# A change to a kernel

A Trainium2 kernel in raw Bass. Each change is traced through the code before it is run; then its result is given, and at the end why.

## The inputs

From the reference program:

~~~python
D_MODEL = 1024
BATCH = 1
SEQ = 1024
DEPTH = 1
DEC_BATCH = 8
DEC_SEQ = 8
PAST_LEN = 8192
PAGE_SIZE = 128
BRANCH_W = D_MODEL // 2
S5_W = BRANCH_W
S5_GROUP = 16
S5_GROUPS = S5_W // S5_GROUP
S5_STATE = 64
S5_DT_MIN = 1e-3
S5_DT_MAX = 1e-1
RWKV_W = BRANCH_W
RWKV_HEAD = 64
RWKV_HEADS = RWKV_W // RWKV_HEAD
DECAY_RANK = 64
ICLR_RANK = 64
GN_EPS = 64e-5
POOL_W = BRANCH_W
POOL_WINDOWS = (2, 4, 8, 16)
POOL_GROUPS = len(POOL_WINDOWS)
POOL_GW = POOL_W // POOL_GROUPS
POOL_BUF = max(POOL_WINDOWS) - 1
N_BRANCH = 3
RWKV_SHIFT_W = 3 * RWKV_W + DECAY_RANK + ICLR_RANK
IN_SIZES = (S5_W, S5_W, RWKV_SHIFT_W, RWKV_W, POOL_W, POOL_W, N_BRANCH * D_MODEL)
IN_W = sum(IN_SIZES)
IN_SPLITS = tuple(int(o) for o in np.cumsum(IN_SIZES)[:-1])
RWKV_SPLITS = tuple(int(o) for o in np.cumsum((RWKV_W, RWKV_W, RWKV_W, DECAY_RANK)))
NORM_EPS = 1e-6
kernel_name = "hybrid_s5_rwkv7_pool_gated_decoder_step"
~~~

The reference program's inputs, by name, type and shape:

~~~text
x_prompt: float32 [1, 1024, 1024]
x_sample: float32 [8, 8, 1024]
state_s5_re: float32 [1, 8, 32, 64]
state_s5_im: float32 [1, 8, 32, 64]
state_rwkv: float32 [1, 8, 8, 64, 64]
state_shift: float32 [1, 8, 1664]
state_pool: float32 [1, 8, 15, 512]
norm_pre: float32 [1, 1024]
norm_post: float32 [1, 1024]
w_in: float32 [1, 1024, 7296]
s5_lam_re: float32 [1, 32, 64]
s5_lam_im: float32 [1, 32, 64]
s5_log_dt: float32 [1, 32]
s5_b_re: float32 [1, 32, 64, 16]
s5_b_im: float32 [1, 32, 64, 16]
s5_c_re: float32 [1, 32, 16, 64]
s5_c_im: float32 [1, 32, 16, 64]
s5_d: float32 [1, 512]
s5_w_glu: float32 [1, 512, 512]
rwkv_mu: float32 [1, 1664]
rwkv_w0: float32 [1, 512]
rwkv_w_w2: float32 [1, 64, 512]
rwkv_a0: float32 [1, 512]
rwkv_w_a2: float32 [1, 64, 512]
rwkv_k_k: float32 [1, 512]
rwkv_k_a: float32 [1, 512]
rwkv_r_k: float32 [1, 8, 64]
rwkv_gn_w: float32 [1, 512]
rwkv_gn_b: float32 [1, 512]
pool_w: float32 [1, 4, 128, 128]
pool_scale: float32 [1, 512]
w_up_s5: float32 [1, 512, 1024]
w_up_rwkv: float32 [1, 512, 1024]
w_up_pool: float32 [1, 512, 1024]
w_o: float32 [1, 1024, 1024]
~~~

## The kernel

This version passes the check below. Parts that the changes do not touch are left out, as marked.

~~~python
from contextlib import ExitStack
import numpy as np
import concourse.bass as bass
from concourse import mybir
ALU = mybir.AluOpType
ACT = mybir.ActivationFunctionType
AX = mybir.AxisListType
F32 = mybir.dt.float32
F32R = mybir.dt.float32r
P = 128
D = 1024
KT = D // P
SEQ = 1024
NB, NS = 8, 8
NT = SEQ + NB * NS
W = 512
WB = W // P
H, HD = 8, 64
C = 64
RB = 13
G, GC = 32, 16
L5 = 8
J5 = NT // L5
JP = SEQ // L5
# ... lines 25 to 46 left out
class Chain:
    def __init__(self, eng, sem, base=0):
        self.eng, self.sem, self.base, self.n = eng, sem, base, 0
    def after(self, ins):
        ins.then_inc(self.sem, 1)
        self.n += 1
    def wait(self, back=0):
        self.eng.wait_ge(self.sem, self.base + (self.n - back))
# ... lines 55 to 57 left out
def phase_start(nc, io, e):
    with nc.semaphore("ident_made") as made, nc.semaphore("eps_made") as eps, nc.Block() as block:
# ... lines 60 to 67 left out
        def _(pool):
            pool.memset(e.ident, 0.0).then_inc(made, 1)
            pool.wait_ge(made, 1)
            pool.affine_select(out=e.ident, in_=e.ident, compare_op=ALU.not_equal, fill=1.0, base=0, pattern=[[-1, P]],
                               channel_multiplier=1).then_inc(made, 1)
# ... lines 73 to 78 left out
class Setup:
    def __init__(self, nc, io, e, ctx):
        sem = lambda n: nc.alloc_semaphore(name=n)
        self.io, self.e = io, e
        self.rows = ctx.enter_context(nc.sbuf_tensor("vec_rows", [NVEC, P], F32))
# ... lines 84 to 86 left out
        self.loaded, self.masks, self.flipped, self.made = sem("setup_loaded"), sem("setup_masks"), sem("setup_flipped"), sem("setup_made")
# ... lines 88 to 92 left out
        for name, (at, k) in VAT.items():
# ... lines 94 to 97 left out
    def gpsimd(self, pool, lo):
        e, masks = self.e, self.masks
        ch = Chain(pool, masks)
        def select(out, base, pattern, mult, fill=0.0, op=ALU.is_ge):
            ch.wait()
            ch.after(pool.affine_select(out=out, in_=out, compare_op=op, fill=fill, base=base,
                                        pattern=pattern, channel_multiplier=mult))
# ... lines 105 to 112 left out
        for h0 in (0, C):
            select(e.eye2[h0:h0 + C, :], 0, [[-1, C]], 1, 1.0, ALU.not_equal)
# ... lines 115 to 123 left out
        for h0 in (0, C):
            select(e.up_strict[h0:h0 + C, :], -1, [[1, C]], -1)
            select(e.up_incl[h0:h0 + C, :], 0, [[1, C]], -1)
            select(e.pair_st[h0:h0 + C, :].rearrange("p (q h) -> p q h", h=2)[:, :, 1], 0, [[-2, C // 2]], 1, -1.0, ALU.not_equal)
# ... lines 128 to 149 left out
    def vector(self, dve):
        e, ps, ps2, flipped, made = self.e, self.ps, self.ps2, self.flipped, self.made
        ch = Chain(dve, made)
# ... lines 153 to 156 left out
        at = VAT["k_a"][0]
        ch.after(dve.tensor_scalar(e.one_minus_ka[:, :], e.vec[:, at:at + 4], -1.0, 1.0, ALU.mult, ALU.add))
        ch.wait()
def phase_norm(nc, io, e):
    with ExitStack() as ctx:
        sem = lambda n: nc.alloc_semaphore(name=n)
        sb = lambda n, s, d=F32: ctx.enter_context(nc.sbuf_tensor(n, s, d))
# ... lines 164 to 168 left out
        sq_done, root_done, rs_done, xn_done, flipped, hi_done, lo_done = [sem(n) for n in (
# ... lines 170 to 293 left out
        at = 0
# ... lines 295 to 309 left out
class MakeParams:
    LOADS = 17
    def __init__(self, nc, io, ctx, room_a, room_b, room_c):
        sem = lambda n: ctx.enter_context(nc.semaphore(n))
        sb = lambda n, s, d=F32: ctx.enter_context(nc.sbuf_tensor(n, s, d))
# ... lines 315 to 317 left out
        at = 2 * G * GC
# ... lines 319 to 327 left out
        self.loaded, self.flipped, self.taken, self.angle, self.sines, self.chain, self.made = [sem("par_" + n) for n in (
            "loaded", "flipped", "taken", "angle", "sines", "chain", "made")]
    def sync(self, sp):
# ... lines 331 to 333 left out
        for half in range(2):
            hs = slice(HD * half, HD * half + HD)
# ... lines 336 to 365 left out
    def vector(self, dve):
        ch = Chain(dve, self.chain)
        tt, ts = dve.tensor_tensor, dve.tensor_scalar
# ... lines 369 to 414 left out
            ch.wait()
            ch.after(tt(wv[:, 0, q + 1, :], u1, u2, ALU.subtract))
            op(ts(wv[:, 1, q + 1, :], u3, 2.0, None, ALU.mult))
            if q >= 2:
                a, b = wv[:, 0, q + 1, :], wv[:, 1, q + 1, :]
                ch.after(tt(u1, a, a, ALU.mult))
                op(tt(u2, b, b, ALU.mult))
                op(tt(u3, u1, u2, ALU.add))
                op(ts(u3, u3, -0.5, 1.5, ALU.mult, ALU.add))
                ch.after(tt(a, a, u3, ALU.mult))
                op(tt(b, b, u3, ALU.mult))
        op(tt(m2, mag, mag, ALU.mult))
        op(tt(m2, m2, m2, ALU.mult))
        op(tt(v.mag8, m2, m2, ALU.mult))
        ch.after(dve.memset(pw[:, 0, 0, :], 1.0))
        ch.after(dve.memset(pw[:, 1, 0, :], 0.0))
        ch.after(dve.tensor_copy(pw[:, 0, 1, :], ar))
        op(dve.tensor_copy(pw[:, 1, 1, :], ai))
        t3 = lambda k, m: tmp[:, k * 256:k * 256 + m * G].rearrange("p (s g) -> p s g", s=m)
        m = 1
        while m < L:
            w = [pw[:, z, m:m + 1, :].to_broadcast((P, m, G)) for z in range(2)]
            x, y = pw[:, 0, 1:m + 1, :], pw[:, 1, 1:m + 1, :]
            for z, (a, b, o) in enumerate(((0, 1, ALU.subtract), (1, 0, ALU.add))):
                ch.after(tt(t3(0, m), x, w[a], ALU.mult))
                op(tt(t3(1, m), y, w[b], ALU.mult))
                op(tt(pw[:, z, m + 1:2 * m + 1, :], t3(0, m), t3(1, m), o))
            m *= 2
        ch.after(tt(u1, lr, lr, ALU.mult))
        op(tt(u2, li, li, ALU.mult))
        op(tt(den, u1, u2, ALU.add))
        ch.after(dve.reciprocal(den, den))
        op(ts(ar, ar, -1.0, None, ALU.add))
        for dst, (x, y, o) in ((cor, (lr, li, ALU.add)), (coi, (li, lr, ALU.subtract))):
            a_, b_ = (ar, ai)
            ch.after(tt(u1, a_ if o == ALU.add else b_, lr, ALU.mult))
            op(tt(u2, b_ if o == ALU.add else a_, li, ALU.mult))
            op(tt(u3, u1, u2, o))
            op(tt(dst, u3, den, ALU.mult))
        op(ts(braw[0:HD, 1], braw[0:HD, 1], -1.0, None, ALU.mult))
        gb = lambda x: x.rearrange("p (g o) -> p g o", o=1).to_broadcast((P, G, GC))
        ta, tb = (tmp[:, k * 512:(k + 1) * 512].rearrange("p (g c) -> p g c", g=G) for k in range(2))
        for z, o in enumerate((ALU.add, ALU.subtract)):
            ch.after(tt(ta, braw[:, z], gb(cor), ALU.mult))
            op(tt(tb, braw[:, 1 - z], gb(coi), ALU.mult))
            op(tt(bt[:, z], ta, tb, o))
        dve.sem_inc(self.made, 1)
FIRST_S5 = 14
PER_BATCH = 12
GB = G // WB
SUBS = [(0, 3), (3, 6), (6, 8)]
def later(b):
    return 1 if b < WB - 1 else 0
def phase_project(nc, io, e):
    blocks, R = FIRST_BLOCKS, RW
    n_it, L = len(blocks) // R, L5
    units = len(UNITS)
    with ExitStack() as ctx:
        sem = lambda n: nc.alloc_semaphore(name=n)
        sb = lambda n, s, d=F32: ctx.enter_context(nc.sbuf_tensor(n, s, d))
        wst, whi, wlo, w_loaded, hi_done, lo_done = e.wst, e.whi, e.wlo, e.w_loaded, e.w_hi, e.w_lo
        out, ps = e.proj_out, e.proj_ps
        Q = [ctx.enter_context(nc.psum_tensor(f"s5_ps{i}", [P, 512], F32)) for i in range(5)]
        stored = [sem(f"p_stored{i}") for i in range(R)]
        mm_done, ev_done, zero = e.p_mm, e.p_ev, sem("p_zero")
        es_flat, rot_flat, gsc_flat = e.s5_rooms
        es = es_flat[:, :].rearrange("p (z g n) -> p z g n", z=2, g=GB)
        rot = rot_flat[:, :].rearrange("p (z g j) -> p z g j", z=2, g=GB)
        gsc = gsc_flat[:, :].rearrange("p (g j) -> p g j", g=GB)
        par = e.par
        par.ps, par.c_ps = Q[0:2], Q[2:4]
        v = par.v
        dtab, toep = sb("s5_dtab", [P, GB, L + 1, GC]), sb("s5_toep", [P, GB, P])
        ebuf_flat = sb("s5_ebuf", [P, GB * L * GC])
        ebuf = ebuf_flat[:, :].rearrange("p (g s c) -> p g s c", g=GB, s=L)
        kt = ebuf_flat[0:GC, :].rearrange("p (g n) -> p g n", g=GB)
        rtmp = sb("rot_tmp", [P, 2, GB, JP // 2])
        u5, hprev, ycut = sb("s5_u", [P, GB, J5]), sb("s5_hprev", [P, GB, J5]), sb("s5_ycut", [P, GB, J5])
        xs, fin = sb("s5_x_sample", [P, G, NB]), sb("s5_fin", [P, G])
        ta_flat, t_b = sb("s5_ta", [P, 3 * 3 * JP]), sb("s5_tb", [P, 2, 3, JP])
# ... lines 495 to 508 stand in the diff
        def sub(b, k):
            a, z = SUBS[k]
            return slice(a, z), z - a, 3 * b + k
        with nc.Block() as block:
            @block.sync
            def _(sp):
                def store(n):
                    sp.wait_ge(ev_done, LAST_UNIT[n] + 1)
                    if n < WB:
                        sp.dma_start(e.u5_scr[:, n], out[:, n % R, 1:1 + NT].rearrange("p (s j) -> p s j", s=L)).then_inc(stored[n % R], 16)
                    else:
                        sp.dma_start(e.scratch[blocks[n]], out[:, n % R, :]).then_inc(stored[n % R], 16)
                def store_last():
                    n, cut = len(blocks) - 1, 1 + CH[2][0]
                    for a, z, units_done in ((0, cut, units - 1), (cut, NT + 1, units)):
                        sp.wait_ge(ev_done, units_done)
                        sp.dma_start(e.scratch[blocks[n], :, a:z], out[:, n % R, a:z]).then_inc(stored[n % R], 16)
                def load_u5(b):
                    sp.wait_ge(stored[b % R], 16 * (b // R + 1))
                    if b:
                        sp.wait_ge(y_mm, 3 * b)
                    for s in range(L):
                        sp.dma_start(u5[GC * s:GC * s + GC, :, :], e.u5_scr.rearrange("(q c) b s j -> s c b q j", c=GC)[s][:, b]).then_inc(u5_loaded, 16)
                def load_toep(b):
                    sp.wait_ge(skip_in, 2 * (b + 1))
                    sp.wait_ge(toep_zeroed, 1)
                    for s in range(L):
                        sp.dma_start(toep[GC * s:GC * s + GC, :, GC * s:P], kt[:, :, 0:P - GC * s]).then_inc(toep_loaded, 16)
                def store_y(b):
                    sp.wait_ge(y_sb, 3 * (b + 1))
                    for t in range(L):
                        sp.dma_start(e.y5_scr.rearrange("(q c) b t j -> t c b q j", c=GC)[t][:, b], ycut[GC * t:GC * t + GC, :, :]).then_inc(y_st, 16)
                sp.dma_start(skip[:, :], io["s5_d"][0].rearrange("(g c) -> c g", c=GC), allow_slow_non_contiguous=True).then_inc(skip_loaded, 16)
                for n in range(len(blocks) + R):
                    if R <= n < len(blocks) + AHEAD:
                        sp.wait_ge(lo_done, n - R + 1)
                        load_w(sp, io, e, n)
                    if R <= n < len(blocks) + R - 1:
                        store(n - R)
                    if n >= 6 and n % 4 == 2 and (n - 6) // 4 < WB:
                        load_u5((n - 6) // 4)
                    if n >= 8 and n % 4 == 0 and (n - 8) // 4 < WB:
                        load_toep((n - 8) // 4)
                    if n >= 10 and n % 4 == 2 and (n - 10) // 4 < WB:
                        store_y((n - 10) // 4)
                store_last()
                for r in range(R):
                    sp.wait_ge(stored[r], 16 * n_it if r < R - 1 else 16 * (n_it + 1))
                sp.wait_ge(y_st, 16 * WB * L)
                sp.wait_ge(out_st, 64)
            @block.gpsimd
            def _(pool):
                ch = Chain(pool, ptab)
# ... lines 562 to 573 stand in the diff
                        pool.wait_ge(par.made, 1)
                        if b:
                            pool.wait_ge(hdone, 3 * b)
                        ch.after(pool.memset(rot[:, 0, :, 0:1], 1.0))
                        ch.after(pool.memset(rot[:, 1, :, 0:1], 0.0))
                    for q in range(first, last):
                        m = 1 << q
                        for z, (a, c, op) in enumerate(((0, 1, ALU.subtract), (1, 0, ALU.add))):
                            ta, tb = rtmp[:, 0, :, 0:m], rtmp[:, 1, :, 0:m]
                            ch.wait()
                            ch.after(pool.tensor_tensor(ta, rot[:, 0, :, 0:m], gb(v.wv[:, a, 3 + q, gr], m), ALU.mult))
                            ch.after(pool.tensor_tensor(tb, rot[:, 1, :, 0:m], gb(v.wv[:, c, 3 + q, gr], m), ALU.mult))
                            ch.wait()
                            ch.after(pool.tensor_tensor(rot[:, z, :, m:2 * m], ta, tb, op))
                    if last == 7:
                        ch.wait()
                        pool.sem_inc(rot_made, 1)
                def rotate_back(b):
                    for k in range(len(SUBS)):
                        gr, n, at = sub(b, k)
                        pool.wait_ge(scan, GB * b + gr.stop)
                        if at >= 2:
                            pool.wait_ge(hdone, at - 1)
                        pool.tensor_tensor(t_a[:, 1 + at % 2, 0:n, :], gsc[:, gr, :], rot[:, 0, gr, :], ALU.mult).then_inc(back, 1)
                for n in range(R, len(blocks) + 2):
                    if n < len(blocks) + AHEAD:
                        pool.wait_ge(hi_done, n + 1)
                        pool.tensor_tensor(wlo[n % R], wst[n % R], whi[n % R].bitcast(F32), ALU.subtract).then_inc(lo_done, 1)
                    b, at = divmod(n - 6, WB)
                    if n >= 6 and b < WB:
                        if at == 0:
                            rotations(b, 0, 5)
                        if at == 1:
# ... lines 607 to 619 stand in the diff
                    tq = tq_all[:, :].rearrange("p (s g c) -> p s g c", s=3, g=GB)
                    for s0 in range(0, count, 3):
                        some = range(s0, min(s0 + 3, count))
                        for s in some:
                            pb = [gb(v.pw[:, z, power(s), gr], GC) for z in range(2)]
                            ch.after(tt(dst[:, :, s, :], x[:, 0, gr], pb[0], ALU.mult))
                            ch.after(tt(tq[:, s - s0], x[:, 1, gr], pb[1], ALU.mult))
                        ch.wait()
                        for s in some:
                            ch.after(tt(dst[:, :, s, :], dst[:, :, s, :], tq[:, s - s0], o))
                        ch.wait()
                def tables(b):
                    gr = groups(b)
                    if b:
                        dve.wait_ge(toep_loaded, 16 * L * b)
                    table(ebuf, v.bt, gr, lambda s: L - 1 - s, L, ALU.add)
                    dve.sem_inc(etab, 1)
                    if b:
                        dve.wait_ge(y_mm, 3 * b)
                    table(dtab, v.cst, gr, lambda s: s, L + 1, ALU.subtract)
                    dve.sem_inc(dtab_made, 1)
                    if b == 0:
                        dve.wait_ge(skip_loaded, 16)
                    tt(skip_diag[:, :, :], e.ident[0:GC, 0:GC].rearrange("p (o c) -> p o c", o=1).to_broadcast((GC, GB, GC)),
                       skip[:, gr].rearrange("p (g o) -> p g o", o=1).to_broadcast((GC, GB, GC)), ALU.mult).then_inc(skip_in, 1)
                    dve.memset(hprev[:, :, 0:1], 0.0).then_inc(hz, 1)
                    dve.tensor_copy(hprev[:, :, JP:J5].rearrange("p g b -> p b g"), v.h0[:, 0, :, gr]).then_inc(hz, 1)
                    dve.wait_ge(k_sb, 2 * (b + 1))
                    dve.wait_ge(skip_in, 2 * b + 1)
                    tt(kt[:, :, 0:GC], kt[:, :, 0:GC], skip_diag[:, :, :], ALU.add).then_inc(skip_in, 1)
# ... lines 650 to 659 stand in the diff
                    ch.after(tt(hprev[:, gr, 1:JP], ta[:, 0:n, 0:JP - 1], t_b[:, 1, 0:n, 0:JP - 1], ALU.add))
                    ch.wait()
                    dve.sem_inc(hdone, 1)
                def forward(b, k):
                    gr, n, at = sub(b, k)
                    dve.wait_ge(x_mm, at + 1)
                    x, ix = (Q[z][:, 0:n * J5].rearrange("p (g j) -> p g j", g=n) for z in range(2))
                    ch.after(tt(t_a[:, 0, 0:n, :], x[:, :, 0:JP], rot[:, 0, gr, :], ALU.mult))
                    ch.after(tt(t_b[:, 0, 0:n, :], ix[:, :, 0:JP], rot[:, 1, gr, :], ALU.mult))
                    ch.after(dve.tensor_copy(xs[:, GB * b + gr.start:GB * b + gr.stop, :], x[:, :, JP:J5]))
                    ch.wait()
                    dve.sem_inc(x_used, 1)
                    ch.after(tt(t_a[:, 0, 0:n, :], t_a[:, 0, 0:n, :], t_b[:, 0, 0:n, :], ALU.subtract))
                    ch.wait()
                    for q, g in enumerate(range(gr.start, gr.stop)):
                        dve.tensor_tensor_scan(gsc[:, g, :], v.mag8[:, GB * b + g:GB * b + g + 1].to_broadcast((P, JP)), t_a[:, 0, q, :], 0.0,
                                               ALU.mult, ALU.add).then_inc(scan, 1)
                    dve.wait_ge(scan, GB * b + gr.stop)
                for b in range(WB):
                    tables(b)
                    for k in range(len(SUBS)):
                        forward(b, k)
                        if k:
                            rotate_back(b, k - 1)
                    rotate_back(b, len(SUBS) - 1)
                ab = [v.pw[:, z, L:L + 1, :].to_broadcast((P, NB, G)) for z in range(2)]
                ch.after(tt(fa, v.h0[:, 0], ab[0], ALU.mult))
                ch.after(tt(fb, v.h0[:, 1], ab[1], ALU.mult))
                ch.wait()
                ch.after(tt(fa, fa, fb, ALU.add))
                ch.wait()
                ch.after(tt(snew, fa, xs[:, :, :].rearrange("p g b -> p b g"), ALU.add))
                ch.wait()
                dve.sem_inc(fins, 2)
            @block.tensor
            def _(pe):
                def project(u):
                    n, c = UNITS[u]
                    at, w = CH[c]
                    if c == 0:
                        pe.wait_ge(lo_done, n + 1)
                    pe.wait_ge(ev_done, u - 2)
                    for k in range(KT):
                        mm = split_mm(pe, ps[u % R][:, 0:w], whi[n % R][:, k], wlo[n % R][:, k], e.h_hi[:, k, at:at + w],
                                      e.h_lo[:, k, at:at + w], k == 0, k == KT - 1)
                    mm.then_inc(mm_done, 1)
                def flip(b, h):
                    if h:
                        pe.wait_ge(es_sb, 2 * b + 1)
                    elif b:
                        pe.wait_ge(k_sb, 2 * b)
                    pe.wait_ge(etab, b + 1)
                    for g in range(4):
                        mm = pe.transpose(Q[4][:, g * P:(g + 1) * P], ebuf[:, 4 * h + g, :, :].rearrange("p s c -> p (s c)"), e.ident)
                    mm.then_inc(eflip, 1)
                def kernels(b, h):
                    if h:
                        pe.wait_ge(k_sb, 2 * b + 1)
                    else:
                        pe.wait_ge(es_sb, 2 * b + 2)
                    pe.wait_ge(dtab_made, b + 1)
                    for g in range(4):
                        mm = pe.matmul(Q[4][0:GC, g * P:(g + 1) * P], v.bt[:, 0, GB * b + 4 * h + g, :],
                                       dtab[:, 4 * h + g, 0:L, :].rearrange("p t c -> p (t c)"), start=True, stop=True)
                    mm.then_inc(kmm, 1)
                def inputs(b, k):
                    gr, n, at = sub(b, k)
                    if k == 0:
                        pe.wait_ge(u5_loaded, 16 * L * (b + 1))
                        pe.wait_ge(es2_sb, 4 * (b + 1))
                        if b == 0:
                            pe.wait_ge(par.taken, 4)
                    if at:
                        pe.wait_ge(x_used, at)
                    for z in range(2):
# ... lines 735 to 748 stand in the diff
                        pe.wait_ge(toep_loaded, 16 * L * (b + 1))
                        pe.wait_ge(hz, 2 * (b + 1))
                    if at:
                        pe.wait_ge(y_sb, at)
                    pe.wait_ge(hdone, at + 1)
                    for q, g in enumerate(range(gr.start, gr.stop)):
                        o = Q[3][:, q * J5:(q + 1) * J5]
                        pe.matmul(o, toep[:, g, :], u5[:, g, :], start=True, stop=False)
                        mm = pe.matmul(o, dtab[:, g, 1:L + 1, :].rearrange("p t c -> p (t c)"), hprev[:, g, :], start=False, stop=True)
                    mm.then_inc(y_mm, 1)
                def s5(b, at):
                    if at in (3, 4):
                        flip(b, at - 3)
                    if at in (5, 6):
# ... lines 763 to 770 stand in the diff
                        outputs(b - 1, 2)
                def final_states():
                    pe.wait_ge(fins, 2)
                    pe.transpose(Q[0][0:G, 0:P], fin[:, :], e.ident).then_inc(finflip, 1)
                    for q in range(2):
                        mm = pe.transpose(Q[1][:, q * P:(q + 1) * P], snew[:, 4 * q:4 * q + 4, :].rearrange("p b g -> p (b g)"), e.ident)
                    mm.then_inc(finflip, 1)
                for u in range(R, units):
                    if u == units - 1:
                        final_states()
                    project(u)
                    if u == R:
                        par.tensor(pe, e)
                    if u >= FIRST_S5:
                        s5(*divmod(u - FIRST_S5, PER_BATCH))
            @block.scalar
            def _(act):
                def split(n):
                    act.wait_ge(w_loaded[n % R], 16 * (n // R + 1))
                    act.activation(whi[n % R], wst[n % R], ACT.Copy).then_inc(hi_done, 1)
                def take(u):
                    n, c = UNITS[u]
                    at, w = CH[c]
                    if c == 0:
                        act.wait_ge(stored[n % R], 16 * (n // R))
                    act.wait_ge(mm_done, u + 1)
                    if n < WB:
                        act.activation(chunked(out[:, n % R, 1:1 + NT], at, w), by_time(ps[u % R][:, 0:w]), ACT.Copy).then_inc(ev_done, 1)
                    else:
                        act.activation(out[:, n % R, 1 + at:1 + at + w], ps[u % R][:, 0:w], ACT.Copy).then_inc(ev_done, 1)
                def take_es(b, h):
                    r = slice(4 * h, 4 * h + 4)
                    act.wait_ge(eflip, 2 * b + h + 1)
                    if h == 0 and b:
                        act.wait_ge(x_mm, 3 * b)
                    act.activation(es[:, 0, r, :], Q[4][:, :].rearrange("p (g n) -> p g n", g=4), ACT.Copy).then_inc(es_sb, 1)
                    act.wait_ge(es_sb, 2 * b + h + 1)
                    act.activation(es[:, 1, r, 0:HD], es[:, 0, r, HD:P], ACT.Copy, scale=-1.0).then_inc(es2_sb, 1)
                    act.activation(es[:, 1, r, HD:P], es[:, 0, r, 0:HD], ACT.Copy).then_inc(es2_sb, 1)
# ... lines 810 to 815 stand in the diff
                        act.wait_ge(y_st, 16 * L * b)
                    act.wait_ge(y_mm, at + 1)
                    act.activation(ycut[:, gr, :], Q[3][:, 0:n * J5].rearrange("p (g j) -> p g j", g=n), ACT.Copy).then_inc(y_sb, 1)
                def s5(b, at):
                    if at in (3, 4):
# ... lines 821 to 826 stand in the diff
                        take_y(b - 1, 2)
                act.wait_ge(zero, R)
                for u in range(R, units):
                    if u == units - 1:
                        act.wait_ge(finflip, 2)
                        act.activation(fin_rows[:, :], Q[0][0:G, 0:P], ACT.Copy).then_inc(fin_sb, 1)
                        act.activation(s_rows[:, :, :], Q[1][:, 0:2 * P].rearrange("p (q n) -> p q n", q=2), ACT.Copy).then_inc(fin_sb, 1)
                        act.wait_ge(fin_sb, 2)
                        for z, name in enumerate(("re", "im")):
                            zs = slice(HD * z, HD * z + HD)
                            act.dma_start(e.outs["p_s5_" + name][0, 0], fin_rows[:, zs]).then_inc(out_st, 16)
                            act.dma_start(e.outs["s_s5_" + name][0].rearrange("b g n -> (b g) n").rearrange("(q p) n -> p q n", p=P), s_rows[:, :, zs]).then_inc(out_st, 16)
                    take(u)
                    if u == 6:
                        par.scalar(act)
                    if u >= FIRST_S5:
                        s5(*divmod(u - FIRST_S5, PER_BATCH))
                    if u in LAST_UNIT and LAST_UNIT.index(u) + R < len(blocks) + AHEAD:
                        split(LAST_UNIT.index(u) + R)
FILL_BLOCKS = ([B_S5Z + b for b in range(4)] + [B_RWZ + b for b in range(4)] + [B_PLZ + b for b in range(4)]
               + [B_GATE + b for b in range(24)])
PIECES = 4
BEFORE = {"turn": 5, "A": 8, "T": 10, "X0": 12, "XT0": 14, "X1": 16, "XT1": 18, "X2": 20, "XT2": 22, "X3": 24, "XT3": 26,
          "X4": 28, "XT4": 28, "Z0": 30, "W0": 30, "S0": 32, "Z1": 33, "W1": 33, "S1": 35, "O": 36, "lora": 37, "ssq": 40,
          "ON": 42, "end": 48}
BEFORE_SAMPLE = {"turn": 8, "A": 16, "T": 24}
HEAD = {"lora": 12, "ssq": 20, "end": 24}
N_FILL = len(FILL_BLOCKS)
N_PIECES = N_FILL * 3 * PIECES
N_UNITS = N_FILL * 3
GLU0 = N_UNITS
UP0 = N_UNITS + 3 * WB
def pieces(i, stage_name):
    at = HEAD["end"] + i * BEFORE["end"]
    if i < TILES:
        return at + BEFORE[stage_name]
    return min(N_PIECES, at + BEFORE_SAMPLE.get(stage_name, N_PIECES))
UP_WEIGHTS = ("w_up_s5", "w_up_rwkv", "w_up_pool")
UPS = [(br, m, c) for br in range(3) for m in range(KT) for c in range(3)]
N_UP = len(UPS)
PAIR = 6
POOL_AT = (8, 10, 13, 14)
XY = 4
OUT_AT = 2 * KT
PROD = [((1, 2), 0), ((3, 5), 0), ((3, 5), 1), ((4, 0), 0)]
XB, TXB, XTB = (1, 2), (3, 5), (4, 0)
class Tile:
    def __init__(self, e, i, prompt):
        self.i, self.prompt = i, prompt
        self.T = P if prompt else NB * NS
        self.halves = (0, 1) if prompt else (0,)
        self.turned = slice(0, P) if prompt else slice(C, P)
        self.levels = 5 if prompt else 2
        self.strict = e.up_strict if prompt else e.s_strict
        self.incl = e.up_incl if prompt else e.s_incl
        self.keep = e.keep_p if prompt else e.keep_s
        self.step = C if prompt else NS
    def fv(self, t):
        return t[:, 0:4 * self.T].rearrange("p (b t) -> p b t", b=4)
def phase_rwkv(nc, io, e):
    with ExitStack() as ctx:
        sem = lambda n: nc.alloc_semaphore(name=n)
        sb = lambda n, s, d=F32: ctx.enter_context(nc.sbuf_tensor(n, s, d))
        wst, whi, wlo, stage = e.fw, e.fw_hi, e.fw_lo, sb("f_out", [P, 3, CH[0][1]])
        fps = [ctx.enter_context(nc.psum_tensor(f"f_ps{i}", [P, 512], F32)) for i in range(2)]
        fw_loaded = [sem(f"fw_loaded{i}") for i in range(2)]
        f_stored = [sem(f"f_stored{i}") for i in range(3)]
        fw_hi, fw_lo, f_mm, f_free = sem("fw_hi"), sem("fw_lo"), sem("f_mm"), sem("f_bank_free")
        tiles = ExitStack()
        sb = lambda n, s, d=F32: tiles.enter_context(nc.sbuf_tensor(n, s, d))
        raw, feats = sb("raw", [P, RB, P + 1]), sb("beta_kappa_rho", [P, 3, 4 * P])
        pm_all = sb("pm", [P, 2 * RB * P + 3 * P])
        pms = [pm_all[:, n * RB * P:(n + 1) * RB * P].rearrange("p (r t) -> p r t", t=P) for n in range(2)]
        fm = lambda n: sb(n, [P, 4 * P])[:, :]
        tw = sb("tw", [64, P])
        sg, av, cs, pr, pi, kk0, sq, nr, kk, kf, bonus, y_tile = (fm(n) for n in (
            "sg", "a_bC", "cs", "decay_prod", "decay_inv", "kk0_b", "sq_alpha", "norm_kC", "kk", "kf_gsq", "rk_bonus", "y_tile"))
        bb, bC, kC, alpha, bt = kk0, av, nr, sq, bonus
        beta, kappa, rho = (feats[:, n] for n in range(3))
        heads3 = lambda n: sb(n, [P, H, HD])[:, :, :]
# ... lines 907 to 914 left out
        gsq, on = kf.rearrange("p (h k) -> p h k", h=H), xm
# ... lines 916 to 924 left out
        sb = lambda n, s, d=F32: ctx.enter_context(nc.sbuf_tensor(n, s, d))
# ... lines 926 to 955 left out
        (y5_loaded, w5_loaded, z5_loaded, gelu, u_made, out5, hi5, lo5, r_prod, r_hi, r_lo, gated, summed, m_hi, m_lo,
         t_loaded, flip_old, flip, tails, taken, stored, p_ready, p_chain, p_mm, p_out, p_hi, p_lo) = [sem("e_" + n) for n in (
             "y5_loaded", "w5_loaded", "z5_loaded", "gelu", "u_made", "out5", "hi5", "lo5", "r_prod", "r_hi", "r_lo", "gated", "summed",
             "m_hi", "m_lo", "t_loaded", "flip_old", "flip", "tails", "taken", "stored", "p_ready", "p_chain", "p_mm", "p_out", "p_hi", "p_lo")]
        (wo_split, wo_made, gp_loaded, o_mm, o_sq, o_s1_done, o_root_done, o_rs, o_normed, o_summed) = [sem("o_" + n) for n in (
            "w_hi", "w_lo", "g_loaded", "mm", "sq", "s1_done", "root_done", "rs", "normed", "summed")]
        wo_loaded = [sem(f"o_w_loaded{i}") for i in range(2)]
        xr_loaded, yo_stored = [sem(f"o_x_loaded{i}") for i in range(XY)], [sem(f"o_y_stored{i}") for i in range(XY)]
        out_tiles = [(t * P, P if t < TILES else NB * NS) for t in range(TILES + 1)]
        yz_loaded = [sem(f"e_yz_loaded{i}") for i in range(2)]
        g_loaded = [sem(f"e_g_loaded{i}") for i in range(3)]
        ux_loaded = [sem(f"e_ux_loaded{i}") for i in range(2)]
# ... lines 968 to 970 left out
        Q = [ctx.enter_context(nc.psum_tensor(f"q{i}", [P, 512], F32)) for i in range(6)]
        ev = {n: sem("r_" + n) for n in (
            "raw_loaded", "pm", "shift", "tanh", "lora_mm", "gates", "sq", "ssq_mm", "floor", "root", "cs", "decay", "kf", "feat",
            "bonus", "turned", "turned_sb", "prod_mm", "t_init", "tm_mm", "tm_sb", "prod_sb", "abm", "abm0", "x_mm", "x_sb",
            "tx_mm", "tmn", "xt_mm", "ttn", "y_mm", "y_sb", "z0_mm", "w_sb", "tw_mm", "nz_sb", "s1_mm", "s_sb", "o0_mm",
# ... lines 976 to 997 left out
        with nc.Block() as block:
# ... lines 999 to 1142 left out
            def _(act):
# ... lines 1144 to 1185 left out
                def body(t):
# ... lines 1187 to 1206 left out
                    evacuate("turn")
                    for q, bank in enumerate((4, 5, 0)):
                        act.wait_ge(ev["turned"], i * 3 + (q + 1))
                        if t.prompt:
                            d, rows = (vt, bCt, kCt)[q], slice(0, P)
                        else:
                            d, rows = (vz, kCs, kCs)[q], (slice(0, T), slice(T, P), slice(0, T))[q]
# ... lines 1214 to 1218 left out
                    for n in range(t.levels):
                        evacuate(f"X{n}")
                        for q in range(2):
                            act.wait_ge(ev["x_mm"], level_at(t, n, q))
                            act.activation(xm[t.turned, 4 * q:4 * q + 4], q4(XB[q])[t.turned], ACT.Copy).then_inc(ev["x_sb"], 1)
                    act.wait_ge(ev["y_mm"], i + 1)
                    act.activation(yk[t.turned], Q[3][t.turned, :].rearrange("p (h k) -> p h k", h=H), ACT.Copy).then_inc(ev["y_sb"], 1)
# ... lines 1226 to 1229 left out
                    for c in t.halves:
                        evacuate(f"W{c}")
                        rows = slice(C * c, C * c + C) if t.prompt else slice(T, P)
                        tw_ = Q[3][:, :].rearrange("p (h k) -> p h k", h=H)
                        if t.prompt:
                            act.wait_ge(ev["tw_mm"], i * 2 + (c + 1))
                            other = slice(C * (1 - c), C * (1 - c) + C)
# ... lines 1237 to 1412 left out
            def _(dve):
                ch_sem = sem("r_vec_chain")
                ch = Chain(dve, ch_sem)
                tt = dve.tensor_tensor
                def shift(t, part):
# ... lines 1418 to 1428 left out
                    elif part < 3:
                        rs = (slice(0, 7), slice(7, RB))[part - 1]
# ... lines 1431 to 1480 left out
                def body(t):
# ... lines 1482 to 1495 left out
                    rows, rs = slice(0, T), t.turned
# ... lines 1497 to 1504 left out
                    for n, (dst, m) in enumerate(((ak, t.strict), (rk, t.incl), (rb, t.incl)), 1):
                        to = rows
                        if n == 3 and not t.prompt:
                            dst, to = rk, slice(T, P)
                        dve.wait_ge(ev["prod_mm"], i * 4 + (3, 3, 4)[n - 1])
                        ch.after(tt(half(dst[to], 0), prod(n, 0, to), mb(m, to), ALU.mult))
                        tt(half(dst[to], 1), prod(n, 1, to), mb(m, to), ALU.mult).then_inc(ev["prod_sb"], 1)
# ... lines 1512 to 1515 left out
                    for n in range(t.levels):
                        for q in range(2):
                            hs = slice(4 * q, 4 * q + 4)
# ... lines 1519 to 1523 left out
                    for c in t.halves:
                        dve.wait_ge(ev["y_sb"], i + 1)
                        if t.prompt:
                            rc = slice(C * (1 - c), C * (1 - c) + C)
# ... lines 1528 to 1637 left out
                pch = Chain(dve, p_chain)
# ... lines 1639 to 1701 left out
                def out_rows(t):
# ... lines 1703 to 1710 left out
                    for h in range(2):
                        d = slice(512 * h, 512 * h + 512)
# ... lines 1713 to 1783 left out
            def _(pe):
                mm_ = pe.matmul
                one = dict(start=True, stop=True)
                def sample_state():
# ... lines 1788 to 1793 left out
                    for r, bank in enumerate((0, 3, 4, 5)):
                        for q in range(8):
                            for par in (0, 1):
                                h0 = slice(HD * par, HD * par + HD)
# ... lines 1798 to 1865 left out
                def out_mm(t, h, k):
                    at, n = out_tiles[t]
                    d = slice(512 * h, 512 * h + 512)
# ... lines 1869 to 1933 left out
                def body(t):
                    i, fv, T = t.i, t.fv, t.T
                    def fill(stage_name):
# ... lines 1937 to 1940 left out
                    fill("turn")
                    if not t.prompt:
                        pe.wait_ge(ev["s0_sb"], 4)
                    for q, (bank, src) in enumerate(((4, None), (5, bC), (0, kC))):
                        if q == 1:
                            fill("A")
# ... lines 1947 to 1955 left out
                    for n, (l, r_) in enumerate(((beta, alpha), (kappa, alpha), (kappa, rho), (beta, rho))):
# ... lines 1957 to 1959 left out
                        def product(to, z):
                            for b in range(4):
                                for c in t.halves:
                                    for par in (0, 1):
                                        h0 = slice(HD * par, HD * par + HD)
                                        mm = mm_(Q[banks[par]][C * to[c]:C * to[c] + C, (4 * z + b) * C:(4 * z + b + 1) * C], fv(l)[h0, b, C * c:C * c + C],
# ... lines 1966 to 1970 left out
                    fill("T")
                    pe.wait_ge(ev["t_init"], i + 1)
                    for q in range(2):
                        for h in range(4 * q, 4 * q + 4):
                            for c in t.halves:
                                hc, ho = (slice(C * k, C * k + C) for k in (1 - c, c))
                                mm = mm_(Q[XB[q]][ho, (h % 4) * C:(h % 4 + 1) * C], tt_[hc, h, :], e.ident[hc, hc], **one)
                        mm.then_inc(ev["tm_mm"], 1)
                    for n in range(t.levels):
                        fill(f"X{n}")
# ... lines 1981 to 1985 left out
                        for q in range(2):
# ... lines 1987 to 1993 left out
                            mm.then_inc(ev["x_mm"], 1)
                        if n == 0:
                            pe.wait_ge(ev["prod_sb"], i * 3 + 3)
                        if last:
# ... lines 1998 to 2002 left out
                            mm.then_inc(ev["y_mm"], 1)
                        fill(f"XT{n}")
# ... lines 2005 to 2017 left out
                    def by_state(c, co, l, s, banks):
                        for b in range(4):
                            for par in (0, 1):
                                h0 = slice(HD * par, HD * par + HD)
                                mm = mm_(Q[banks[par]][C * co:C * co + C, b * HD:(b + 1) * HD], fv(l)[h0, b, C * c:C * c + C], s[h0, b, :], **one)
                        return mm
                    def to_state(c, l, r, fresh):
                        for b in range(4):
                            for par in (0, 1):
                                h, rows = 2 * b + par, slice(C * c, C * c + C)
# ... lines 2028 to 2030 left out
                    if t.prompt:
                        for c in t.halves:
                            fill(f"Z{c}")
                            s = (s_a, s_b)[c]
                            if c == 0:
# ... lines 2036 to 2040 left out
                                pe.wait_ge(ev["y_sb"], i + 1)
# ... lines 2042 to 2048 left out
                            fill(f"W{c}")
# ... lines 2050 to 2053 left out
                            fill(f"S{c}")
                            pe.wait_ge(ev["nz_sb"], i * 2 + (c + 1))
                            to_state(c, bCt, nz, False).then_inc(ev["s1_mm"], 1)
                        fill("O")
# ... lines 2058 to 2066 left out
                        fill("lora")
                        lora(after)
                        fill("ssq")
                        norms(after)
                    else:
                        fill("Z0")
# ... lines 2073 to 2075 left out
                        for b in range(4):
                            for x in range(NB):
                                for par in (0, 1):
                                    h0 = slice(HD * par, HD * par + HD)
# ... lines 2080 to 2084 left out
                        for z, bank in enumerate((2, 4)):
                            for b in range(4):
                                of = zo[:, z, b * NB:(b + 1) * NB, :].rearrange("p q s -> p (q s)")
                                if z == 0:
                                    mm_(Q[bank][T:P, b * P:(b + 1) * P], of, e.ident, **one)
                                else:
                                    mm = pe.transpose(Q[bank][0:T, b * P:(b + 1) * P], of, e.ident)
# ... lines 2092 to 2094 left out
                        pe.wait_ge(ev["y_sb"], i + 1)
# ... lines 2096 to 2135 left out
                    fill("ON")
# ... lines 2137 to 2140 left out
                    if t.prompt:
                        fill("end")
# ... lines 2143 to 2168 left out
def build(nc, io, outs):
# ... lines 2170 to 2176 left out
    with ExitStack() as ctx:
        sb = lambda n, s, d=F32: ctx.enter_context(nc.sbuf_tensor(n, s, d))
# ... lines 2179 to 2182 left out
        with ExitStack() as rctx:
# ... lines 2184 to 2208 left out
            with ExitStack() as pctx:
# ... lines 2210 to 2214 left out
                e.s5_rooms = [sbp(n, [P, k]) for n, k in (("s5_es", 2 * GB * P), ("s5_rot", 2 * GB * JP), ("s5_scan", GB * JP))]
# ... lines 2216 to 2301 left out
~~~

## The check

Each version is built for the chip and then run in the instruction-level simulator with its race detector on. The run must end, and the outputs must be finite and agree with the reference within bounds. A version can fail by a data race, a semaphore race, a deadlock, NaN or inf, wrong values, a read of memory that it has not written, or a refusal by the build. The simulator fills memory that was never written with NaN and refuses most reads of bytes that still belong to an earlier tile. The race detector takes semaphore waits and drains, with what follows from them, as order. Queue order serves between TensorE's matmuls and transposes, except in the row-tile case below; on another engine it does not order a compute instruction's write after an earlier compute instruction's read, whatever the distance. It also counts as data races, when nothing orders them, two engines on one PSUM bank and 32-partition quadrant, reads included; two matmuls from different row tiles of one tiling mode into one bank and quadrant; and two Pool instructions in which different Q7 cores both read or both write the same 16 partitions, the cores being counted from each operand's start partition. A wait on an engine's compute instruction covers its earlier compute instructions. Most reads of SBUF or PSUM bytes last written under another tensor's name are refused, padding included.

## Change 1, to the kernel above

~~~diff
--- before.py
+++ after.py
@@ -495,14 +495,15 @@
         t_a = ta_flat[:, :].rearrange("p (n g j) -> p n g j", n=3, g=3)
         snew, fa, fb = (ta_flat[:, n * NB * G:(n + 1) * NB * G].rearrange("p (b g) -> p b g", g=G) for n in range(3))
         tq_all = sb("t5_tmp", [P, 3 * GB * GC])
-        perm = sb("s5_perm", [P, P])
+        half_turn, sign = sb("s5_half_turn", [P, 2, 3 * JP]), sb("s5_sign", [P, 1])
         skip, skip_diag = sb("s5_skip", [GC, G]), sb("s5_skip_diag", [GC, GB, GC])
         fin_rows, s_rows = sb("s5_fin_rows", [G, P]), sb("s5_s_rows", [P, 2, P])
-        (etab, dtab_made, eflip, es_sb, es2_sb, kmm, k_sb, skip_loaded, skip_in, toep_zeroed, toep_loaded, u5_loaded, rot_made, permd,
-         x_mm, x_used, scan, back, i_mm, hz, hdone, y_mm, y_sb, y_st, fins, finflip, fin_sb, out_st, chain, ptab) = [sem("s5_" + n) for n in (
+        (etab, dtab_made, eflip, es_sb, es2_sb, kmm, k_sb, skip_loaded, skip_in, toep_zeroed, toep_loaded, u5_loaded, rot_made, sign_made,
+         x_mm, x_used, scan, back, hz, hdone, y_mm, y_sb, y_st, fins, finflip, fin_sb, out_st, chain, ptab) = [sem("s5_" + n) for n in (
              "etab", "dtab_made", "eflip", "es_sb", "es2_sb", "kmm", "k_sb", "skip_loaded", "skip_in", "toep_zeroed", "toep_loaded",
-             "u5_loaded", "rot_made", "permd", "x_mm", "x_used", "scan", "back", "i_mm", "hz", "hdone", "y_mm", "y_sb", "y_st", "fins",
+             "u5_loaded", "rot_made", "sign_made", "x_mm", "x_used", "scan", "back", "hz", "hdone", "y_mm", "y_sb", "y_st", "fins",
              "finflip", "fin_sb", "out_st", "chain", "ptab")]
+        swapped = [sem(f"s5_swapped{i}") for i in range(2)]
         gb = lambda x, m: x.rearrange("p (g o) -> p g o", o=1).to_broadcast((P, GB, m))
         def groups(b):
             return slice(GB * b, GB * b + GB)
@@ -562,12 +563,6 @@
                 for r in range(R):
                     pool.memset(out[:, r, 0:1], 0.0).then_inc(zero, 1)
                 pool.memset(toep[:, :, :], 0.0).then_inc(toep_zeroed, 1)
-                pc = Chain(pool, permd)
-                pc.after(pool.memset(perm[:, :], 0.0))
-                for base, fill in ((HD, 1.0), (-HD, -1.0)):
-                    pc.wait()
-                    pc.after(pool.affine_select(out=perm[:, :], in_=perm[:, :], compare_op=ALU.not_equal, fill=fill, base=base,
-                                                pattern=[[-1, P]], channel_multiplier=1))
                 def rotations(b, first, last):
                     gr = groups(b)
                     if first == 0:
@@ -607,13 +602,14 @@
                             rotations(b, 5, 7)
                         if at == 3:
                             rotate_back(b)
-                pool.wait_ge(permd, 3)
                 pool.wait_ge(lo_done, len(blocks) + AHEAD)
             @block.vector
             def _(dve):
                 ch = Chain(dve, chain)
                 tt = dve.tensor_tensor
                 dve.memset(e.s_a[:, :, :], 0.0)
+                dve.memset(sign[0:HD], -1.0).then_inc(sign_made, 1)
+                dve.memset(sign[HD:P], 1.0).then_inc(sign_made, 1)
                 par.vector_take(dve)
                 par.vector(dve)
                 def table(dst, x, gr, power, count, o):
@@ -650,10 +646,12 @@
                     dve.wait_ge(rot_made, b + 1)
                 def rotate_back(b, k):
                     gr, n, at = sub(b, k)
-                    dve.wait_ge(i_mm, at + 1)
-                    ig = Q[2][:, 0:n * JP].rearrange("p (g j) -> p g j", g=n)
+                    dve.wait_ge(swapped[at % 2], 32 * (at // 2 + 1))
+                    if at == 0:
+                        dve.wait_ge(sign_made, 2)
+                    ig = half_turn[:, at % 2, 0:n * JP].rearrange("p (g j) -> p g j", g=n)
                     ta = t_a[:, 1 + at % 2]
-                    ch.after(tt(t_b[:, 1, 0:n, :], ig, rot[:, 1, gr, :], ALU.mult))
+                    ch.after(dve.scalar_tensor_tensor(out=t_b[:, 1, 0:n, :], in0=ig, scalar=sign[:, 0:1], in1=rot[:, 1, gr, :], op0=ALU.mult, op1=ALU.mult))
                     ch.wait()
                     dve.wait_ge(back, at + 1)
                     ch.after(tt(fin[:, GB * b + gr.start:GB * b + gr.stop], ta[:, 0:n, JP - 1], t_b[:, 1, 0:n, JP - 1], ALU.add))
@@ -735,14 +733,6 @@
                         for q, g in enumerate(range(gr.start, gr.stop)):
                             mm = pe.matmul(Q[z][:, q * J5:(q + 1) * J5], es[:, z, g, :], u5[:, g, :], start=True, stop=True)
                     mm.then_inc(x_mm, 1)
-                def turn(b, k):
-                    gr, n, at = sub(b, k)
-                    if at == 0:
-                        pe.wait_ge(permd, 3)
-                    pe.wait_ge(scan, GB * b + gr.stop)
-                    if at:
-                        pe.wait_ge(hdone, at)
-                    pe.matmul(Q[2][:, 0:n * JP], perm[:, :], gsc[:, gr, :].rearrange("p g j -> p (g j)"), start=True, stop=True).then_inc(i_mm, 1)
                 def outputs(b, k):
                     gr, n, at = sub(b, k)
                     if k == 0:
@@ -763,8 +753,6 @@
                         kernels(b, at - 5)
                     if at in (7, 8, 9):
                         inputs(b, at - 7)
-                    if 0 <= at - 8 - later(b) < 3:
-                        turn(b, at - 8 - later(b))
                     if 0 <= at - 9 - later(b) < 3:
                         outputs(b, at - 9 - later(b))
                     if at == 0 and b and later(b - 1):
@@ -810,6 +798,13 @@
                 def take_kernels(b, h):
                     act.wait_ge(kmm, 2 * b + h + 1)
                     act.activation(kt[:, 4 * h:4 * h + 4, :], Q[4][0:GC, :].rearrange("p (g n) -> p g n", g=4), ACT.Copy).then_inc(k_sb, 1)
+                def swap(b, k):
+                    gr, n, at = sub(b, k)
+                    act.wait_ge(scan, GB * b + gr.stop)
+                    if at >= 2:
+                        act.wait_ge(hdone, at - 1)
+                    for to, of in ((slice(0, HD), slice(HD, P)), (slice(HD, P), slice(0, HD))):
+                        act.dma_start(half_turn[to, at % 2, 0:n * JP].rearrange("p (g j) -> p g j", g=n), gsc[of, gr, :]).then_inc(swapped[at % 2], 16)
                 def take_y(b, k):
                     gr, n, at = sub(b, k)
                     if k == 0 and b:
@@ -821,6 +816,8 @@
                         take_es(b, at - 3)
                     if at in (5, 6):
                         take_kernels(b, at - 5)
+                    if at in (8, 9, 10):
+                        swap(b, at - 8)
                     if 0 <= at - 9 - later(b) < 3:
                         take_y(b, at - 9 - later(b))
                     if at == 0 and b and later(b - 1):
~~~

### Trace

1. The hunks, in diff order.
 - Buffers: `perm` [P,P] goes. `half_turn` [P,2,3*JP] and `sign` [P,1] come in.
 - Semaphores: `permd` and `i_mm` go. `sign_made` and `swapped[0..1]` come in.
 - Pool: the build of `perm` and the closing `wait_ge(permd, 3)` go.
 - DVE: two memsets fill `sign`.
 - DVE `rotate_back`: reads `half_turn` instead of bank Q[2], through `scalar_tensor_tensor`.
 - PE: `turn` and its call go.
 - ACT: `swap(b, k)` issues two DMAs from `gsc` into `half_turn`, called at `at` 8, 9, 10.

2. Is the arithmetic the same? The removed select with `base=HD` put 1.0 where p + 64 - i = 0, so perm[p, p+64] = 1. The other put -1.0 at perm[p, p-64]. The product is perm.T @ gsc, so rows 64..127 received +gsc[0..63] and rows 0..63 received -gsc[64..127]. The DMAs put gsc[64..127] into rows 0..63 and gsc[0..63] into rows 64..127. `sign` is -1.0 on `0:HD` and 1.0 on `HD:P`. The instruction computes (ig * sign) * rot[:,1], the same product without a pass through the array. Values agree.

3. Shapes and rooms. JP = 128, GB = 8, SUBS have n = 3, 3, 2. The DMA target is 64 partitions by n*128 floats, viewed as [64, n, 128]; the source `gsc[of, gr, :]` is [64, n, 128]. For k = 2 only columns 0..255 are written, and only 0..255 are read, so no leftover is consumed. Partition is dim 0 on both sides. There is no cast, so the ACT queue is legal under the Trainium skill's DMA page.

4. Is `scalar_tensor_tensor` legal? `half_turn`, `rot` and `sign` are all SBUF fp32 starting at partition 0. The quadrant trouble described on the Trainium skill's VectorE page needs inputs that start in different quadrants, so it does not arise. The scalar is a [P,1] operand. Output `t_b[:, 1, 0:n, :]` matches in shape.

5. Who writes `sign` before its read? Two DVE memsets write partitions 0..63 and 64..127, each incrementing `sign_made`. At `at == 0`, DVE waits for 2, which only both can supply. Later reads follow on the same engine after that wait. Covered.

6. Can the DMA read `gsc` early? `act.wait_ge(scan, GB * b + gr.stop)` gives 3, 6, 8 for b = 0 and 27, 30, 32 for b = 3. Each scan increments once on completion, so every scan of the group has landed.

7. Can a scan overwrite `gsc` while the DMA still reads? `forward(b+1, k)` rewrites the same columns. In DVE program order it comes after `rotate_back(b, k)`, which waits on `swapped` for both DMAs and on `back` for Pool's read. The removed PE read had its order from `i_mm`; the replacement order comes from `swapped`. No gap is left.

8. Can a DMA overwrite a `half_turn` slot still being read? For at = 2 (slot 0), ACT waits `hdone >= 1`, which follows `rotate_back` of at = 0 and its `ch.wait()`. For at = 3, `hdone >= 2`, after at = 1. For at = 11, `hdone >= 10`, after at = 9. The slot's reader is finished each time, and that reader had waited for the earlier DMAs, so write after write is ordered too.

9. Could partial DMA counts meet the wait? Each use of a slot adds 16 + 16 = 32. The waits are 32 for at 0 and 1, 64 for at 2 and 3, and 192 for at 10 and 11. The next pair on one semaphore is issued only after `hdone` shows that the previous full wait has passed, so no increments of a later pair can fill in. This is the hazard that the Trainium skill's DMA page describes for a shared semaphore, and the two-slot split closes it.

10. Does ACT now block in a cycle? At b = 0, `swap(0,0)` runs at u = 22. It needs scans from `inputs(0,0)`, which PE issues at u = 21; `project` there needs only ACT takes already done. `swap(0,1)` at u = 23 needs `forward(0,1)`, which precedes `rotate_back(0,0)` on DVE. `swap(0,2)` at u = 24 needs `forward(0,2)`, which stands after `rotate_back(0,0)`; that needs `swap(0,0)`, issued two units before, and `back >= 1` from Pool.

11. Can Pool supply that `back`? Pool reaches `rotate_back(0)` at n = 9, after `hi_done >= 10`, the split of block 9. With R = 3 (suggested by `ev_done, u - 2`) and three units to a block, that split follows u = 20, before ACT blocks at u = 24. The old `take_y(0,0)` also needed this same `back` at u = 24. No cycle for b = 0, and b = 1, 2 shift by 12.

12. The last trip, b = 3, has `later` = 0. Does it close? `swap(3,0)` is at `at` 8, `swap(3,1)` comes before `take_y(3,0)` at 9, and `swap(3,2)` before `take_y(3,1)` at 10. `outputs(3,0)` needs `hdone` 10, which needs only `swap(3,0)` and `forward(3,1)`. `inputs(3,2)` stands before `outputs(3,0)` on PE at `at` 9, so `forward(3,2)` is fed. `outputs(3,2)` at 11 needs `swap(3,2)`, issued at 10. Closed.

13. Did a removed wait protect another access? `turn` made PE wait on `scan` and `hdone`. `inputs` still waits `x_used` before rewriting Q[0] and Q[1]; `outputs` waits `hdone` and `y_sb` itself, and `par.taken` is awaited before the first `inputs`. Pool's `permd` wait guarded only `perm`. Nothing else depended on them.

14. Space: 3072 B plus `sign` against 512 B freed, about 2.5 KiB more per partition, and one more semaphore net. The totals stand in left-out lines and cannot be formed.

15. The riskiest new access is the DMA pair into a reused `half_turn` slot; `act.wait_ge(hdone, at - 1)` with the 32-count wait closes it. Races, values and progress all hold on the printed lines. The forecast is that the version passes, with a residual doubt over SBUF room.

Verdict before the run: it passes the check (chance of passing: 82 in 100).

### Result

The version passed the check. It also gave the right result on a Trainium2 chip.

## Why change 1 passed

A near version failed with a semaphore race:

~~~text
SemaphoreRace: Activation (I-4001) increments semaphore 155:s5_swapped from 32 to 48 and is not ordered after DVE (I-1661)'s wait for it >= 32, which can be met by Activation (I-3996) (incremented it to 16), Activation (I-3997) (incremented it to 32) and also by Activation (I-3997) (incremented it to 32) and this update: on hardware the wait may pass after either.
~~~

From that version to this one:

~~~diff
--- before.py
+++ after.py
@@ -500,8 +500,9 @@
         fin_rows, s_rows = sb("s5_fin_rows", [G, P]), sb("s5_s_rows", [P, 2, P])
         (etab, dtab_made, eflip, es_sb, es2_sb, kmm, k_sb, skip_loaded, skip_in, toep_zeroed, toep_loaded, u5_loaded, rot_made, sign_made,
-         x_mm, x_used, scan, back, swapped, hz, hdone, y_mm, y_sb, y_st, fins, finflip, fin_sb, out_st, chain, ptab) = [sem("s5_" + n) for n in (
+         x_mm, x_used, scan, back, hz, hdone, y_mm, y_sb, y_st, fins, finflip, fin_sb, out_st, chain, ptab) = [sem("s5_" + n) for n in (
              "etab", "dtab_made", "eflip", "es_sb", "es2_sb", "kmm", "k_sb", "skip_loaded", "skip_in", "toep_zeroed", "toep_loaded",
-             "u5_loaded", "rot_made", "sign_made", "x_mm", "x_used", "scan", "back", "swapped", "hz", "hdone", "y_mm", "y_sb", "y_st", "fins",
+             "u5_loaded", "rot_made", "sign_made", "x_mm", "x_used", "scan", "back", "hz", "hdone", "y_mm", "y_sb", "y_st", "fins",
              "finflip", "fin_sb", "out_st", "chain", "ptab")]
+        swapped = [sem(f"s5_swapped{i}") for i in range(2)]
         gb = lambda x, m: x.rearrange("p (g o) -> p g o", o=1).to_broadcast((P, GB, m))
         def groups(b):
@@ -646,5 +647,5 @@
                 def rotate_back(b, k):
                     gr, n, at = sub(b, k)
-                    dve.wait_ge(swapped, 32 * (at + 1))
+                    dve.wait_ge(swapped[at % 2], 32 * (at // 2 + 1))
                     if at == 0:
                         dve.wait_ge(sign_made, 2)
@@ -804,5 +805,5 @@
                         act.wait_ge(hdone, at - 1)
                     for to, of in ((slice(0, HD), slice(HD, P)), (slice(HD, P), slice(0, HD))):
-                        act.dma_start(half_turn[to, at % 2, 0:n * JP].rearrange("p (g j) -> p g j", g=n), gsc[of, gr, :]).then_inc(swapped, 16)
+                        act.dma_start(half_turn[to, at % 2, 0:n * JP].rearrange("p (g j) -> p g j", g=n), gsc[of, gr, :]).then_inc(swapped[at % 2], 16)
                 def take_y(b, k):
                     gr, n, at = sub(b, k)
~~~

The easiest place to break is the completion count of the half-turn DMAs. Two swaps can be in flight at once: beyond its `scan` wait, which `forward` meets before `rotate_back(0,0)`, `swap` holds a DMA back only by `act.wait_ge(hdone, at - 1)` from at = 2 on, so the DMAs of at = 1 may be issued before DVE has passed its wait for at = 0.

The near version counted every swap on one `swapped`, with `dve.wait_ge(swapped, 32 * (at + 1))`. The message shows the result: I-3996 and I-3997 raise it to 16 and 32, and I-4001 raises it from 32 to 48 unordered with DVE I-1661's wait for >= 32. I-4001 is likely the first DMA of at = 1. On the chip a DMA's 16 arrives as separate increments from up to 16 engines, so increments of the later pair could fill the count while part of the earlier pair is still missing; the DMA page asks for one semaphore per in-flight slot.

Here each slot has its own, `swapped[at % 2]`, awaited at `32 * (at // 2 + 1)`. The next pair on that semaphore, at + 2, is issued only after `hdone >= at + 1`, which DVE raises after its wait for at. The same `hdone` wait keeps the slot's bytes safe.

The trace in hindsight. The forecast was right. Step 9 decided it: it named the shared-count hazard, counted 32, 64 and 192, and tied the next pair to `hdone`. Step 8 closed the reuse of the slot's bytes, step 7 the rewriting of `gsc`. Two "only"s are too strong. Step 12 says that `hdone` 10 "needs only `swap(3,0)` and `forward(3,1)`", but `rotate_back(3,0)` also waits for `back` to reach 10, from Pool. Step 10 says that `project` at u = 21 "needs only ACT takes already done", but where `c == 0`, as at u = 21 on step 11's guess of three units to a block, it also waits `lo_done` from Pool. Neither wait closes a cycle, as the pass shows. Step 11 rested on a guess, "With R = 3 (suggested by `ev_done, u - 2`)", since R and the order of units are left out; the pass settles that no deadlock occurs. Step 14's open doubt over SBUF room, formed from left-out totals, is settled too: the version built and ran.

To carry over. When a change makes DMAs fill a two-slot buffer, check that each slot has its own completion semaphore and that the DMAs of the slot's next fill raise it only after the consumer's full-count wait, or after all the increments which that wait counts.
